# A change to a kernel

A Trainium2 kernel in Tile. Each change is traced through the code before it is run; then its result is given, and at the end why.

## The inputs

From the reference program:

~~~python
D_MODEL = 1024
BATCH = 1
SEQ = 512
DEPTH = 2
GRID_W = 64
CTX_LEN = 256
HEAD_DIM = 64
H_ATT = 6
H_KV = 2
H_RET = 4
H_SSD = 6
SSD_GROUPS = 2
SSD_STATE = 128
SSD_CONV = 5
D_ATT = H_ATT * HEAD_DIM
D_KV = H_KV * HEAD_DIM
D_RET = H_RET * HEAD_DIM
D_SSD = H_SSD * HEAD_DIM
D_XBC = D_SSD + 2 * SSD_GROUPS * SSD_STATE
D_MIX = D_ATT + D_RET + D_SSD
D_FF = 4 * D_MODEL
IN_SPLITS = (D_ATT, D_KV, D_KV, D_RET, D_RET, D_RET, D_RET, D_SSD, D_XBC, 2 * H_SSD)
D_IN = sum(IN_SPLITS)
Q_BLOCK = 128
CHUNK = 128
ROPE_THETA = 10000.0
EPS = 1e-6
F32 = jnp.float32
kernel_name = 'hybrid_parallel_heads_dit_block'
_first_inputs = setup_inputs
_narrow_inputs = setup_inputs
~~~

The reference program's inputs, by name, type and shape:

~~~text
x: float32 [1, 512, 1024]
c: float32 [1, 1024]
ctx: float32 [1, 256, 1024]
c_ctx: float32 [1024]
w_mod: float32 [2, 1024, 6144]
b_mod: float32 [2, 6144]
norm_g: float32 [2, 4, 1024]
w_in: float32 [2, 1024, 2956]
w_out: float32 [2, 1024, 1024]
q_norm_g: float32 [2, 64]
k_norm_g: float32 [2, 64]
ret_decay_logit: float32 [2, 2, 4]
ret_gn_g: float32 [2, 256]
ret_gn_b: float32 [2, 256]
ssd_conv_w: float32 [2, 5, 896]
ssd_conv_b: float32 [2, 896]
ssd_dt_bias: float32 [2, 2, 6]
ssd_a_log: float32 [2, 2, 6]
ssd_d: float32 [2, 6]
ssd_norm_g: float32 [2, 384]
w_ff1: float32 [2, 1024, 4096]
w_ff2: float32 [2, 4096, 1024]
~~~

## The kernel

This version passes the check below. Parts that the changes do not touch are left out, as marked.

~~~python
from contextlib import ExitStack
import numpy as np
import concourse.bass as bass
import concourse.tile as tile
from concourse import mybir
from concourse._compat import with_exitstack
F32 = mybir.dt.float32
F32R = mybir.dt.float32r
F16 = mybir.dt.float16
I32 = mybir.dt.int32
BF16 = mybir.dt.bfloat16
AF = mybir.ActivationFunctionType
# ... lines 13 to 15 left out
DRAM = bass.MemoryType.DRAM
D = 1024
SEQ = 512
CTX = 256
TOK = SEQ + CTX
DEPTH = 2
KC = D // 128
FF = 4 * D
# ... lines 24 to 31 left out
def shape_constants():
# ... lines 33 to 37 left out
    half = 32
    inv = np.float32(THETA) ** (-np.arange(0, half, 2, dtype=np.float32) / np.float32(half))
# ... lines 40 to 57 left out
def run(gen, n=99):
    for _ in range(n):
        if next(gen, 0) == 0:
            break
@with_exitstack
def tile_hybrid_backbone(
# ... lines 64 to 73 left out
    w_out,
# ... lines 75 to 91 left out
):
    nc = tc.nc
    V, S, G, T = nc.vector, nc.scalar, nc.gpsimd, nc.tensor
    def dump(name, ap):
        if dbg is not None and name in dbg:
            nc.sync.dma_start(dbg[name], ap)
    cp = ctx.enter_context(tc.tile_pool(name="cp", bufs=1))
    sm = ctx.enter_context(tc.tile_pool(name="sm", bufs=2))
    wp = ctx.enter_context(tc.tile_pool(name="wp", bufs=1))
    pp = ctx.enter_context(tc.tile_pool(name="pp", bufs=2, space=PSUM))
    dp = ctx.enter_context(tc.tile_pool(name="dp", bufs=1, space=DRAM))
    def pA(shape, name):
        return pp.tile(shape, F32, tag="pa", name=name)
    def pB(shape, name):
        return pp.tile(shape, F32, tag="pb", name=name)
    def pC(shape, name):
        return pp.tile(shape, F32, tag="pc", name=name)
# ... lines 109 to 111 left out
    G.memset(sel, 0.0)
    G.memset(sel[:, 0:4:3], 1.0)
    ones = sel[:, 0:1]
    grp = {}
    for n in (2, 4):
        grp[n] = cp.tile([128, n], F32, name=f"grp{n}")
        G.memset(grp[n], 0.0)
        for g in range(n):
            G.memset(grp[n][g * 128 // n : (g + 1) * 128 // n, g : g + 1], 1.0)
    epsc = cp.tile([128, 1], F32, name="epsc")
    G.memset(epsc, EPS)
# ... lines 123 to 126 left out
    def rsqrt(y, xin, n, use):
# ... lines 128 to 133 left out
        for _ in range(3):
# ... lines 135 to 140 left out
    def rsqrt_mean(y, ssum, use, D=D, n=1):
        h = sm.tile([128, n], F32, tag=f"mh_{use}", name="rm_h", bufs=3 if n == 1 else 1)
        t = sm.tile([128, n], F32, tag=f"mt_{use}", name="rm_t", bufs=3 if n == 1 else 1)
        S.activation(t, ssum, AF.Sqrt, scale=1.0 / D, bias=epsc)
        V.tensor_scalar(h, ssum, -0.5 / D, -0.5 * EPS, ALU.mult, ALU.add)
# ... lines 146 to 168 left out
    def wraw(src, shape, name):
        r = wp.tile([128, 1024], F32, tag="wr", name=f"wr_{name}", bufs=3)
        v = r[:, : shape[1] * shape[2]].rearrange("p (a b) -> p a b", a=shape[1])
        for s_ap, c0, n0 in src:
            nc.sync.dma_start(v[:, :, c0 : c0 + n0], s_ap)
        return v
    def wunit(src, shape, name, lo_eng=None, pool=None):
        h = (pool or wp).tile([128, 2144 if pool is None else 2048], F32R, tag="wh", name=f"wh_{name}", bufs=2 if name[:2] == "o1" and pool else 1 if pool else 3)
        l = (pool or wp).tile([128, 2144 if pool is None else 2048], F32R, tag="wl", name=f"wl_{name}", bufs=2 if name[:2] == "o1" and pool else 1 if pool else 3)
        A, n = shape[1], shape[2]
        hv = h[:, : A * n].rearrange("p (a b) -> p a b", a=A)
        lv = l[:, : A * n].rearrange("p (a b) -> p a b", a=A)
        step = min(A, 1024 // n)
        for a0 in range(0, A, step):
            an = min(step, A - a0)
            r = wraw(src(a0, an), (128, an, n), f"{name}_{a0}")
            S.activation(hv[:, a0 : a0 + an], r, AF.Copy)
            (lo_eng or V).tensor_tensor(lv[:, a0 : a0 + an], r, hv[:, a0 : a0 + an].bitcast(F32), ALU.subtract)
        return hv, lv
    def wcols(w, k0, cols):
        return lambda a0, an: [(krows(w, k0 + a0, an, c, n), o, n) for c, o, n in cols]
    def krows(w, k0, kn, c0, cn):
        return w[k0 * 128 : (k0 + kn) * 128, c0 : c0 + cn].rearrange("(k p) n -> p k n", p=128)
# ... lines 192 to 194 left out
    cps = pC([128, 16], "cps")
# ... lines 196 to 198 left out
    S.activation(craw, cps, AF.Copy, scale=0.5)
    S.activation(cth, craw, AF.Tanh)
    csil = cp.tile([128, KC, 2], F32, name="csil")
    V.scalar_tensor_tensor(csil.rearrange("p k v -> p v k"), cth.rearrange("p (v k) -> p v k", v=2), 1.0,
                           craw.rearrange("p (v k) -> p v k", v=2), ALU.add, ALU.mult)
    chl = cp.tile([128, KC, 4], F32R, name="chl")
    V.tensor_copy(chl[:, :, 0:4:2], csil)
    V.tensor_tensor(chl[:, :, 1:4:2], csil, chl[:, :, 0:4:2].bitcast(F32), ALU.subtract)
    grow = [dp.tile([2, 2, D], F32, name=f"grow{l}") for l in range(DEPTH)]
    pcol = [cp.tile([128, R_END], F32, name=f"pcol{l}") for l in range(DEPTH)]
    abc = [cp.tile([128, 4, KC, 2], F32, name=f"abc{l}") for l in range(DEPTH)]
    def load_pcol(l):
# ... lines 211 to 220 left out
        q = pC([128, R_END], f"pps{l}")
        transpose(q, r)
        S.activation(pcol[l], q, AF.Copy)
        V.tensor_scalar(pcol[l][:, R_CW : R_CB + 7], pcol[l][:, R_CW : R_CB + 7], 0.5, None, ALU.mult)
    def mod_cols(l, sec, q, nrow):
# ... lines 226 to 229 left out
        else:
            o = pC([128, 4, nrow], f"mps{l}_{sec}")
            for k in range(4):
                transpose(o[:, k, :], q[:, k * 128 : (k + 1) * 128])
        t = sm.tile([128, 2, 4], F32, tag="mc_t", name=f"mc{l}_{sec}")
# ... lines 235 to 239 left out
        else:
            u = sm.tile([128, 4, 4], F32, tag="mc_u", name=f"mu{l}_{sec}")
            S.activation(u, o, AF.Copy)
# ... lines 243 to 251 left out
        else:
            V.tensor_tensor(t, t, bc(gcol, 1, 2), ALU.mult)
            o = pC([8, 128], f"gps{l}_{sec}")
            transpose(o, t.rearrange("p s k -> p (s k)"))
            r = sm.tile([R_END, 128], F32, tag="prow", name=f"grow{l}_{sec}", bufs=1)[:8]
            S.activation(r, o, AF.Copy)
# ... lines 258 to 260 left out
    def mod_exact(l, sec, raw, row):
        q = pB([2, 512], f"mq{l}_{sec}")
        for k in range(KC):
            v = raw(f"m{l}_{sec}_{k}")
            nc.sync.dma_start(v, w_mod[l, k * 128 : (k + 1) * 128, sec * 512 : (sec + 1) * 512])
            T.matmul(q, csil[:, k, :], v, start=k == 0, stop=k == KC - 1)
            yield
        r = row([2, 512], f"mr{l}_{sec}")
        S.activation(r, q, AF.Copy)
        mod_cols(l, sec, r, 2)
    def mod_whole(l, sec, row):
        q = pB([2, 512], f"mq{l}_{sec}")
        for u in range(4):
            r = wraw(wcols(w_mod[l], 0, [(sec * 512, 0, 512)])(2 * u, 2), (128, 2, 512), f"m{l}_{sec}_{u}")
            for k in range(2):
                T.matmul(q, csil[:, 2 * u + k, :], r[:, k], start=u + k == 0, stop=u + k == 4)
            if u == 3:
                r = row([2, 512], f"mr{l}_{sec}")
                S.activation(r, q, AF.Copy)
            yield
        mod_cols(l, sec, r, 2)
    def mod_split(l, sec, row):
        q = pB([4, 512], f"mq{l}_{sec}")
        for u in range(4):
            if u % 2 == 0:
                hu, lu = wunit(wcols(w_mod[l], 2 * u, [(sec * 512, 0, 512)]), (128, 4, 512), f"m{l}_{sec}_{u}", G)
            h, lo = hu[:, 2 * (u % 2) : 2 * (u % 2) + 2], lu[:, 2 * (u % 2) : 2 * (u % 2) + 2]
            for k in range(2):
                for w in (h, lo):
                    T.matmul(q, chl[:, 2 * u + k, :], w[:, k, :], start=(u == 0 and k == 0 and w is h),
                             stop=(u == 3 and k == 1 and w is lo))
            if u == 3:
                r = row([4, 512], f"mr{l}_{sec}")
                S.activation(r, q, AF.Copy)
            yield
        mod_cols(l, sec, r, 4)
    def mod_sums(l, sec, acc, raw=None):
        for k in range(KC):
            if raw:
                r = raw(f"m{l}_{sec}_{k}")
                nc.sync.dma_start(r, w_mod[l, k * 128 : (k + 1) * 128, sec * 512 : (sec + 1) * 512])
            else:
                if k % 2 == 0:
                    r2 = wraw(wcols(w_mod[l], 0, [(sec * 512, 0, 512)])(k, 2), (128, 2, 512), f"m{l}_{sec}_{k}")
# ... lines 305 to 311 left out
            yield
        yield
        q = pB([128, 4, 2], f"mq{l}_{sec}")
# ... lines 315 to 318 left out
    def cond_cols(n):
        m = 128 // n
        K = D // m
        r = sm.tile([R_END, 128], F32, tag="prow", name="crow_g", bufs=1)
        for s, src in enumerate((c[0], c_ctx)):
            for g in range(n):
                nc.sync.dma_start(r[s * K : (s + 1) * K, g * m : (g + 1) * m], src.rearrange("(k p) -> k p", p=m))
        q = pC([128, 2 * K], "cps_g")
# ... lines 327 to 329 left out
        S.activation(a, q, AF.Copy, scale=0.5)
# ... lines 331 to 333 left out
    def mod_groups(secs, acc, cs):
        n = len(secs)
        m = 128 // n
        for k in range(D // m):
            if k % 2 == 0:
                r2 = wp.tile([128, 1024], F32, tag="wr", name=f"wr_mg{secs[0][0]}_{secs[0][1]}_{k}", bufs=3).rearrange(
                    "p (a b) -> p a b", a=2)
                for g, (l, sec) in enumerate(secs):
# ... lines 342 to 349 left out
            yield
        yield
        q = pB([128, 2, 4, n], f"mq{secs[0][0]}_{secs[0][1]}")
# ... lines 353 to 355 left out
        r = sm.tile([128, 2, 4, n], F32, tag="mg_r", name=f"mg{secs[0][0]}_{secs[0][1]}", bufs=1)
        S.activation(r, q, AF.Copy)
        for g, (l, sec) in enumerate(secs):
            mod_cols(l, sec, r[:, :, :, g].rearrange("p s k -> p k s"), 2)
            yield
    def gate_row(pool, l, which, stream):
        g = pool.tile([128, D], F32, tag="gate", name=f"gr{l}{which}{stream}")
        nc.sync.dma_start(g, grow[l][which, stream].partition_broadcast(128))
        return g
    def norm_stat(src, junk, root=True):
        ss = sm.tile([128, 1], F32, tag="nss", name="nss", bufs=3)
        rs = sm.tile([128, 1], F32, tag="nrs", name="nrs", bufs=3)
        S.activation(junk, src, AF.Square, accum_out=ss)
# ... lines 369 to 371 left out
        V.tensor_scalar(ss, ss, 1.0 / D, EPS, ALU.mult, ALU.add)
        rsqrt(rs, ss, 1, "x")
        return rs
    def modulate(q, xv, tt, l, which, hT, lo_eng=None, ks=(0, KC), cut=KC // 2):
        st = 0 if tt < 4 else 1
        for k in range(*ks):
            A = abc[l][:, 2 * which, k, st : st + 1]
# ... lines 379 to 383 left out
        hi, lo = hT
        kk = slice(*ks)
        S.activation(hi[:, tt, kk], xv[:, kk], AF.Copy)
        (lo_eng or V).tensor_tensor(lo[:, tt, kk], xv[:, kk], hi[:, tt, kk].bitcast(F32), ALU.subtract)
    def norm_tile(src, xh, tt, l, which, hT, lo_eng=None, half_bank=None):
        rs = norm_stat(src, xh)
        S.activation(xh, src, AF.Copy, scale=rs)
        if half_bank:
            q = [half_bank([128, 4, 128], f"nps{j}") for j in range(2)]
            q = [q[k // 4][:, k % 4, :] for k in range(KC)]
        else:
            q = pA([128, KC, 128], "nps")
            q = [q[:, k, :] for k in range(KC)]
        for k in range(KC):
            transpose(q[k], xh[:, k * 128 : (k + 1) * 128])
        modulate(q, xh.rearrange("p (k t) -> p k t", k=KC), tt, l, which, hT, lo_eng)
    def mm3(o, a, b, first, last):
        T.matmul(o, a[0], b[0], start=first, stop=False)
        T.matmul(o, a[0], b[1], start=False, stop=False)
        T.matmul(o, a[1], b[0], start=False, stop=last)
    xmid = [dp.tile([TOK, D], F32, name=f"xmid{l}") for l in range(DEPTH)]
    xend = dp.tile([TOK, D], F32, name="xend")
    def rows(ap, tt):
        return ap[tt * 128 : (tt + 1) * 128, :]
    def x_in(l, tt):
        if l == 0:
            return rows(x[0], tt) if tt < 4 else rows(xctx[0], tt - 4)
        return rows(xend, tt)
    def tiles(pool, name, n=6):
        return (pool.tile([128, n, KC, 128], F32R, tag="bigh", name=f"{name}_h"),
                pool.tile([128, n, KC, 128], F32R, tag="bigl", name=f"{name}_l"))
    def big(pool, name, ntok=TOK):
        return (pool.tile([128, KC, ntok], F32R, tag="bigh", name=f"{name}_h"),
                pool.tile([128, KC, ntok], F32R, tag="bigl", name=f"{name}_l"))
    def kv_unit(l):
        return wunit(wcols(w_in[l], 0, [(KA, 0, 256), (DT0, 256, 12)]), (128, 8, 268), f"kv{l}")
    def xbc_unit(l, js, eng=None):
        n = 128 * len(js)
        return wunit(wcols(w_in[l], 0, [(XBC + js[0] * 128, 0, n)]), (128, 8, n), f"xbc{l}{js[0]}", eng)
    def mixers(l, mp, hT, alloc_mix, kvw=None):
        wc = l < DEPTH - 1
        NQ = 6 if wc else 4
# ... lines 426 to 428 left out
        n9 = lambda shape, name, dt=F32: mp.tile(shape, dt, tag="n9", name=f"{name}{l}", bufs=2)
# ... lines 430 to 440 left out
        qad = dp.tile([TOK, 384], F32, name=f"qad{l}")
        kad = dp.tile([TOK, 128], F32, name=f"kad{l}")
        vad = dp.tile([TOK, 128], F32, name=f"vad{l}")
        qrd = dp.tile([TOK, 256], F32, name=f"qrd{l}")
        krd = dp.tile([TOK, 256], F32, name=f"krd{l}")
        vrd = dp.tile([TOK, 256], F32, name=f"vrd{l}")
        sgd = dp.tile([TOK, 256], F32, name=f"sgd{l}")
        szd = dp.tile([TOK, 384], F32, name=f"szd{l}")
        ssdd = dp.tile([TOK, 384], F32, name=f"ssdd{l}")
        attd = dp.tile([384, TOK], F32, name=f"attd{l}")
# ... lines 451 to 453 left out
        hh, hl = hT
        def tm_group(name, n, cols, nt, consume, banks=(pB,), us=None):
            us = us or [wunit(wcols(w_in[l], 4 * u, cols), (128, 4, n), f"{name}{l}{u}", G if name == "qa" else None) for u in range(2)]
            for tt in range(nt):
                q = banks[tt % len(banks)]([128, 512], f"{name}p{l}{tt}")
                for k in range(KC):
                    u, i = divmod(k, KC // len(us))
                    mm3(q[:, :n], (hh[:, tt, k, :], hl[:, tt, k, :]), (us[u][0][:, i, :], us[u][1][:, i, :]), k == 0, k == KC - 1)
                consume(tt, q)
                yield
        def stage(n, name):
            return mp.tile([128, 512], F32, tag="st", name=f"st_{name}{l}", bufs=3)[:, :n]
        def rope(st, t, nh):
            t2 = s1([128, 384], "rp")[:, : nh * 64]
            sv = sinv[:, t].rearrange("p (x d) -> p x d", x=2)
            G.tensor_tensor(v4(t2)[:, :, :, 0:16], v4(st)[:, :, :, 16:32], bc(sv[:, :, 0:16], 1, nh), ALU.mult)
            G.tensor_tensor(v4(t2)[:, :, :, 16:32], v4(st)[:, :, :, 0:16], bc(sv[:, :, 16:32], 1, nh), ALU.mult)
            G.tensor_tensor(v3(st), v3(st), bc(cosv[:, t], 1, nh), ALU.mult)
            G.tensor_tensor(st, st, t2, ALU.add)
        def qk_norm(q, st, t, nh, goff, ms=None):
            n = nh * 64
            late = ms is not None
# ... lines 476 to 480 left out
            S.activation(st, q, AF.Copy)
            V.tensor_reduce(ms, v3(sq), AX.X, ALU.add)
            G.tensor_tensor(v3(st), v3(st), bc(par[:, goff : goff + 64], 1, nh), ALU.mult)
            if t < 4:
                rope(st, t, nh)
            if not late:
                V.tensor_scalar(ms, ms, 1.0 / 64, EPS, ALU.mult, ALU.add)
                rsqrt(rs, ms, nh, "qk")
                G.tensor_tensor(v3(st), v3(st), bc(rs, 2, 64), ALU.mult)
# ... lines 490 to 492 left out
        def c_kv(t, q):
            if t % 3 == 0 and l == 0:
                kvr[t // 3] = kvt[:, t : t + 3, :]
            elif t % 3 == 0:
                kvr[t // 3] = wp.tile([128, D], F32, tag="wr", name=f"kvr{l}{t}", bufs=3)[:, 0:768].rearrange(
                    "p (t c) -> p t c", t=3)
            S.activation(kvr[t // 3][:, t % 3, :], q[:, 0:256], AF.Copy)
            V.tensor_tensor(dtr[:, t, :], q[:, 256:268], par[:, P_DTB : P_DTB + 12], ALU.add)
        run(tm_group("kv", 268, [(KA, 0, 256), (DT0, 256, 12)], 6, c_kv, (pB, pC), kvw[:1]))
        if l:
            for i in range(2):
                G.tensor_copy(kvt[:, 3 * i : 3 * i + 3], kvr[i])
                kvr[i] = kvt[:, 3 * i : 3 * i + 3]
        def kv_post():
            for i in range(2):
                ts = slice(3 * i, 3 * i + 3)
# ... lines 509 to 517 left out
                for h in range(2):
                    k = kv[:, :, h, :]
                    G.tensor_tensor(k, k, bc(par[:, P_KG : P_KG + 64], 1, 3), ALU.mult)
                    G.tensor_tensor(k, k, bc(rs[:, :, h], 2, 64), ALU.mult)
# ... lines 522 to 524 left out
        def mod_secs(*secs):
            if l == 0:
                for s in secs:
                    yield from (mod_whole if s in (6,7,8,9,) else mod_split)(0, s, lambda shape, name: mp.tile([128, 512], F32, tag="fcol", name=name)[: shape[0]])
        def chain(*gens):
            for g in gens:
                yield from g
# ... lines 532 to 539 left out
        frow = u3([128, TOK], "frow", F32R)
        def decays():
# ... lines 542 to 546 left out
            G.memset(fcol, 0.0)
            q = pC([128, 3, 72], f"cum{l}")
# ... lines 549 to 552 left out
            for o in (0, 32):
                S.activation(fcol[:, :, o : o + 6], qc6[:, 0, :, 0:6], AF.Copy)
                S.activation(fcol[:, :, o + 6 : o + 12], qc6[:, 1, :, 6:12], AF.Copy)
# ... lines 556 to 561 left out
            G.memset(frow[64:128].bitcast(F32), 0.0)
            q = pA([64, TOK], f"frp{l}")
            for t in range(6):
                transpose(q[:, t * 128 : (t + 1) * 128], fcol[:, t, :])
            S.activation(frow[0:64], q, AF.Copy)
# ... lines 567 to 572 left out
        def conv_chunk(j):
            on = wc or j < 5
            h, lo = cwu[j]
# ... lines 576 to 578 left out
            G.memset(cin[:, 0:2], 0.0)
            G.memset(cin[:, 514:518], 0.0)
            if on:
                G.memset(cin[:, 774:776], 0.0)
            for c0, t0, t1 in ((2, 0, 512), (518, 512, 768))[: 2 if on else 1]:
                q = pB([128, 512], f"xbc{l}{j}{t0}")[:, : t1 - t0]
                qv = q.rearrange("p (t c) -> p t c", c=128)
                ts = slice(t0 // 128, t1 // 128)
                for k in range(KC):
                    mm3(qv, (h[:, k, :], lo[:, k, :]), (hh[:, ts, k, :], hl[:, ts, k, :]), k == 0, k == KC - 1)
                S.activation(cin[:, c0 : c0 + t1 - t0], q, AF.Copy)
# ... lines 590 to 602 left out
            if j < 5:
                q = pA([128, 6, 128], f"xt{l}{j}")
# ... lines 605 to 607 left out
                S.activation(o, q, AF.Copy)
        for js in ((3, 4), (5, 6), (0, 1), (2,)):
            h, lo = kvw[1] if js[0] == 3 and len(kvw) > 1 else xbc_unit(l, js)
            for i, j in enumerate(js):
                cwu[j] = (h[:, :, i * 128 : (i + 1) * 128], lo[:, :, i * 128 : (i + 1) * 128])
# ... lines 613 to 619 left out
        def ssd_mask(g):
            q = pA([128, 6, 128], f"G{l}{g}")
# ... lines 622 to 627 left out
        def ssd_head_a(h):
# ... lines 629 to 631 left out
            for d in range(2):
                r = 6 * d + h
                qf = pA([128, 6, 128], f"F{l}{h}{d}")
# ... lines 635 to 646 left out
            G.tensor_tensor(tb[:, :NQ], gf[:, 1, :NQ], bc(dtv[:, :NQ, 6 + h], 2, 128), ALU.mult)
            for t in range(NQ):
                V.scalar_tensor_tensor(tb[:, t, :], gf[:, 0, t, :], dtv[:, t, h : h + 1], tb[:, t, :], ALU.mult, ALU.add)
            G.tensor_tensor(tb[:, :NQ], tb[:, :NQ], a[:, :NQ], ALU.mult)
            mats[h] = tb
        def ssd_head_b(h):
            o = 64 * (h % 2)
            xc = slice((h // 2) * 128, (h // 2 + 1) * 128)
            for t0, t1 in ((0, 4), (4, 6))[: 2 if wc else 1]:
                q = pC([128, t1 - t0, 128], f"yi{l}{h}{t0}")
# ... lines 657 to 662 left out
        def ssd_state(i):
            for d in range(2):
                t = orders[d][i]
                st = sst[d]
                hs = slice(6 * d, 6 * d + 6)
# ... lines 668 to 671 left out
                if i > 0 and (wc or t < 4):
                    q = pC([128, 6, 64], f"in{l}{d}{i}")
# ... lines 674 to 680 left out
                if i < 5:
                    q = pC([128, 6, 64], f"ds{l}{d}{i}")
# ... lines 683 to 685 left out
                    if i == 0:
                        S.activation(st, q, AF.Copy)
# ... lines 688 to 693 left out
        G.memset(qss, 1.0)
        def c_qa(t, q):
            st = stage(384, f"qa{t}")
            qk_norm(q[:, 0:384], st, t, 6, P_QG, qss[:, t, :])
            nc.sync.dma_start(tv(qad)[:, t, :], st)
        def c_krv(t, q):
            st = stage(512, f"krv{t}")
            S.activation(st, q, AF.Copy)
# ... lines 702 to 705 left out
        def c_qg(t, q):
            st = stage(512, f"qg{t}")
            th = s1([128, 384], f"th{t}")[:, 0:256]
            S.activation(st[:, 0:256], q[:, 0:256], AF.Copy)
            S.activation(th, q[:, 256:512], AF.Tanh, scale=0.5)
            S.activation(st[:, 256:512], q[:, 256:512], AF.Copy, scale=0.5)
# ... lines 712 to 716 left out
        def c_z(t, q):
            st = stage(384, f"zt{t}")
            hz = s1([128, 384], f"zh{t}")
            S.activation(st, q[:, 0:384], AF.Tanh, scale=0.5)
            S.activation(hz, q[:, 0:384], AF.Copy, scale=0.5)
            V.scalar_tensor_tensor(st, st, 1.0, hz, ALU.add, ALU.mult)
            nc.sync.dma_start(tv(szd)[:, t, :], st)
        fill = chain(tm_group("qa", 384, [(QA, 0, 384)], NQ, c_qa), tm_group("z", 384, [(Z0, 0, 384)], NQ, c_z))
# ... lines 725 to 728 left out
        for h in range(6):
            run(fill, nf[2 * h])
            if h < 5:
                ssd_head_a(h + 1)
            run(fill, nf[2 * h + 1])
            ssd_state(h)
            if h == 0:
                for t in range(NQ):
                    (G, V)[t % 2].tensor_tensor(v3(y_tok[:, t]), v3(xs_tok[:, t]), bc(par[:, P_SD : P_SD + 6], 2, 64), ALU.mult)
            ssd_head_b(h)
        run(fill)
        ssq = sm.tile([128, 6], F32, tag="ssq", name=f"ssq{l}")
        rq = sm.tile([128, 6], F32, tag="rqs", name=f"rqs{l}")
        G.memset(ssq, 1.0)
        for t in range(NQ):
# ... lines 744 to 746 left out
            G.tensor_tensor(yv, yv, sz, ALU.mult)
# ... lines 748 to 750 left out
        for t in range(NQ):
            S.activation(y_tok[:, t, :], y_tok[:, t, :], AF.Copy, scale=rq[:, t : t + 1])
        nc.sync.dma_start(tv(ssdd, NQ), y_tok[:, :NQ, :])
        def dup_T(d, h, nt, nm):
# ... lines 755 to 757 left out
            q = pA([128, TOK], f"dT{nm}{l}")
# ... lines 759 to 761 left out
        def stack_k(d, h, nm):
            q = dup_T(d, h, 6, f"k{nm}")
            k1 = u3([128, TOK], f"k1{nm}", F32R)
            S.activation(k1, q, AF.Copy, scale=0.125)
            V.scalar_tensor_tensor(k1[64:128], q[64:128], 0.125, k1[64:128].bitcast(F32), ALU.mult, ALU.subtract)
            return k1
        def split_q(d, h, nm):
            q = dup_T(d, h, NQ, f"q{nm}")
            qh = u3([128, TOK], f"qh{nm}", F32R)
            ql = u3([128, TOK], f"ql{nm}", F32R)
            S.activation(qh[:, :NT], q, AF.Copy)
# ... lines 773 to 778 left out
        S.activation(vat[:, :, :, 0:64], vr4, AF.Copy)
# ... lines 780 to 788 left out
        def att_head(h):
# ... lines 790 to 795 left out
            main, other = (slice(64, 128), slice(0, 64)) if odd else (slice(0, 64), slice(64, 128))
            for tp in range(NQ // 2):
                k0, nk = (0, 6) if tp < 2 else (4, 2)
                PT = [m6([128, 2, 3, 256], f"PT{h}{tp}{i}", F32R) for i in range(2 if nk == 6 else 1)]
                for t in (2 * tp, 2 * tp + 1):
                    qc = slice(t * 128, (t + 1) * 128)
                    q = pA([128, nk * 128], f"s{l}{h}{t}")
# ... lines 803 to 813 left out
                    if t % 2:
                        S.activation(pf, pf, AF.Copy, scale=den[:, t : t + 1])
                    else:
                        V.tensor_scalar(pf, pf, den[:, t : t + 1], None, ALU.mult)
                    dc = slice((t % 2) * 128, (t % 2 + 1) * 128)
                    for i in range(len(PT)):
                        n = min(nk, 3)
                        q2 = pC([128, n, 128], f"pt{l}{h}{t}{i}")
                        for kt in range(n):
                            transpose(q2[:, kt, :], p[:, 3 * i + kt, :])
                        S.activation(PT[i][:, 0, :n, dc], q2, AF.Copy)
                        V.tensor_tensor(PT[i][:, 1, :n, dc], q2, PT[i][:, 0, :n, dc].bitcast(F32), ALU.subtract)
                o = pC([128, 256], f"pv{l}{h}{tp}")
# ... lines 827 to 831 left out
                S.activation(f, o[other], AF.Copy)
                V.tensor_tensor(f, f, o[main], ALU.add)
                nc.sync.dma_start(attd[h * 64 : (h + 1) * 64, tp * 256 : (tp + 1) * 256], f)
                yield
# ... lines 836 to 846 left out
        S.activation(g128, lgc, AF.Exp, scale=128.0)
# ... lines 848 to 859 left out
        def ret_prep(h):
# ... lines 861 to 866 left out
            G.tensor_tensor(kw, dup[0], bc(bc(kwt[:, h], 1, 6), 3, 64), ALU.mult)
            ps = []
            for dd, nm in zip(dup, "kq"):
                q = pA([128, TOK], f"dT{nm}r{h}{l}")
                for t in range(NQ):
                    transpose(q[:, t * 128 : (t + 1) * 128], dd[:, t].rearrange("p a b -> p (a b)"))
                ps.append(q)
            kT, qT = (u3([128, TOK], f"{nm}T{h}")[0:64] for nm in "kq")
            q2 = u3([128, TOK], f"q2{h}")
            S.activation(kT[:, :NT], ps[0][0:64, :NT], AF.Copy, scale=0.125)
            S.activation(qT[:, :NT], ps[1][0:64, :NT], AF.Copy)
# ... lines 878 to 881 left out
        def ret_head(h):
# ... lines 883 to 890 left out
            for t0, t1 in ((0, 4), (4, 6))[: 2 if wc else 1]:
                q = pC([128, t1 - t0, 128], f"rs{l}{h}{t0}")
                for t in range(t0, t1):
                    ts = slice(t * 128, (t + 1) * 128)
                    T.matmul(q[:, t - t0], kT[:, ts], qT[:, ts], start=True, stop=True)
                V.tensor_tensor(R[:, t0:t1], q, bc(W[:, 0:128], 1, t1 - t0), ALU.mult)
            ds = pC([128, 6, 64], f"rd{l}{h}")
            for t in range(6):
                T.matmul(ds[:, t], kw[:, t].rearrange("p a b -> p (a b)"), v[:, t], start=True, stop=True)
            yield
            st = mp.tile([128, 6, 64], F32, tag=f"S{h % 2}", name=f"rst{l}{h}")
            for d, t in ((0, 4), (1, 5))[: 2 if wc else 0]:
                G.memset(st[64 * d : 64 * d + 64, t], 0.0)
            for i in range(5):
                for d in range(2):
                    hp = slice(64 * d, 64 * d + 64)
# ... lines 907 to 911 left out
            yield
            y = pB([128, 6, 64], f"ry{l}{h}")
            for t in range(NQ):
                T.matmul(y[:, t], R[:, t], v[:, t], start=True, stop=False)
                T.matmul(y[:, t], q2[:, t * 128 : (t + 1) * 128], st[:, t], start=False, stop=True)
                if t % 2:
                    yield
            sq = t3([128, 6, 64], f"dsq{h}")[:, :NQ]
            var = sm.tile([128, 6], F32, tag="var", name=f"var{l}{h}")[:, :NQ]
            rs = sm.tile([128, 6], F32, tag="grs", name=f"grs{l}{h}")[:, :NQ]
            S.activation(sq, y[:, :NQ], AF.Square)
            V.tensor_reduce(var, sq, AX.X, ALU.add)
            if True and h == 3:
                rsqrt_mean(rs, var, "gn", 64, NQ)
            else:
                V.tensor_scalar(var, var, 1.0 / 64, EPS, ALU.mult, ALU.add)
                rsqrt(rs, var, NQ, "gn")
            d = ry[pr][:, :NQ, h % 2, :]
            V.tensor_tensor(d, y[:, :NQ], bc(rs, 2, 64), ALU.mult)
            V.tensor_tensor(d, d, gs[h][0], ALU.mult)
            V.tensor_tensor(d, d, gs[h][1], ALU.add)
            if h % 2:
                put_tok(3 + pr, ry[pr].rearrange("p t h d -> p t (h d)")[:, :NQ])
        def ret_gain(h):
            hs = slice(h * 64, (h + 1) * 64)
            gb = s1([128, 2, 64], f"gb{h}")
            for i, ap in enumerate((ret_gn_g[l], ret_gn_b[l])):
                nc.sync.dma_start(gb[:, i], ap[hs].partition_broadcast(128))
            a, b = (ryt[h % 2][:, c : c + 384].rearrange("p (t d) -> p t d", d=64)[:, :NQ] for c in (768, 1152))
            nc.sync.dma_start(a, tv(sgd, NQ)[:, :, hs])
            G.tensor_tensor(b, a, bc(gb[:, 1], 1, NQ), ALU.mult)
            G.tensor_tensor(a, a, bc(gb[:, 0], 1, NQ), ALU.mult)
            gs[h] = (a, b)
        def centre_v(h):
            v = vrr[:, :, h * 64 : (h + 1) * 64]
            mu = sm.tile([128, 6], F32, tag="mu", name=f"mu{l}{h}")
            V.tensor_reduce(mu, v, AX.X, ALU.add)
            V.tensor_scalar(mu, mu, 1.0 / 64, None, ALU.mult)
            V.tensor_tensor(v, v, bc(mu, 2, 64), ALU.subtract)
        def put(kc, q, scale=None, lo_eng=None):
            hi = mh[:, kc, :NT]
            S.activation(hi, q, AF.Copy, scale=1.0 if scale is None else scale)
            if scale is None:
                (lo_eng or V).tensor_tensor(ml[:, kc, :NT], q, hi.bitcast(F32), ALU.subtract)
            else:
                V.scalar_tensor_tensor(ml[:, kc, :NT], q, scale, hi.bitcast(F32), ALU.mult, ALU.subtract)
        def put_tok(kc, f):
            q = pA([128, TOK], f"sT{l}{kc}")
            for t in range(NQ):
                transpose(q[:, t * 128 : (t + 1) * 128], f[:, t, :])
            put(kc, q[:, :NT], None if kc < 5 else pcol[l][:, R_SG + kc - 5 : R_SG + kc - 4])
        def put_ssd(j):
            f = t3([128, 6, 128], f"fr{j}")
            nc.sync.dma_start(f[:, :NQ], tv(ssdd, NQ)[:, :, j * 128 : (j + 1) * 128])
            put_tok(5 + j, f)
        def put_att(j):
            f = t3([128, TOK], f"fa{j}")
            nc.sync.dma_start(f[:, :NT], attd[j * 128 : (j + 1) * 128, :NT])
            put(j, f[:, :NT], None, G)
        fill = chain(tm_group("krv", 512, [(KR, 0, 512)], 6, c_krv),
                     tm_group("qg", 512, [(QR, 0, 256), (GR, 256, 256)], NQ, c_qg), mods_gen)
        att_prep(0)
        for h in range(6):
            if h < 5:
                att_prep(h + 1)
            else:
                ret_decay(0)
            for _ in att_head(h):
                run(fill, 1)
        mixT = alloc_mix()
        mh, ml = mixT
        vrr = m6([128, 6, 256], "vrr")
        nc.sync.dma_start(vrr, tv(vrd))
# ... lines 985 to 998 stand in the diff
                centre_v(h + 1)
            for i, _ in enumerate(ret_head(h)):
# ... lines 1001 to 1040 stand in the diff
            if tt in (0, 4):
# ... lines 1042 to 1059 stand in the diff
        geng = geng or V
        junk = pool.tile([128, 512], F32, tag="junk", name="junk", bufs=2)
# ... lines 1062 to 1067 stand in the diff
            geng.tensor_tensor(t[:, hv[j]], o[j], gate[:, hv[j]], ALU.mult)
        V.tensor_tensor(ss[:, 0:1], ss[:, 0:1], ss[:, 1:2], ALU.add)
        rsqrt_mean(rs, ss[:, 0:1], "o")
        for cs in hv if hT is None and tt == SEQ // 128 - 1 else (slice(0, D),):
            V.scalar_tensor_tensor(xt[:, cs], t[:, cs], rs, xt[:, cs], ALU.mult, ALU.add)
            nc.sync.dma_start(xdst[:, cs], xt[:, cs])
        if hT is not None:
            norm_tile(xt, t, tt, nl, nwhich, hT, eng, half_bank)
    def load_w1(l, b, v, eng=None):
        return wunit(wcols(w_ff1[l], 0, [(b * 512 + v * 256, 0, 256)]), (128, 8, 256), f"f{l}{b}{v}", eng)
    def ff1_part(q, h2T, w, fc, t0, t1):
        hh, hl = h2T
        wh, wl = w
        fs = slice(fc * 128, (fc + 1) * 128)
        ts = slice(t0 // 128, t1 // 128)
        qv = q[:, t0:t1].rearrange("p (t c) -> p t c", c=128)
        for k in range(KC):
            mm3(qv, (wh[:, k, fs], wl[:, k, fs]), (hh[:, ts, k, :], hl[:, ts, k, :]), k == 0, k == KC - 1)
    def ff_begin(l, h2T):
        w = load_w1(l, 0, 0)
        if l < DEPTH - 1:
            q = [pA([128, TOK], f"f1{l}00{fc}") for fc in range(2)]
            for fc in range(2):
                ff1_part(q[fc], h2T, w, fc, 0, 512)
            return (w,), q
        w = (w, load_w1(l, 0, 1))
        q = [pA([128, 2, 512], f"f1{l}0{i}") for i in range(2)]
        q = [q[i // 2][:, i % 2] for i in range(4)]
        for i in range(2):
            ff1_part(q[i], h2T, w[i // 2], i % 2, 0, 256)
        return w, q
    def ff_phase(l, fp, h2T, pre, alloc_next):
        wc = l < DEPTH - 1
        NQ = 6 if wc else 4
        NT = NQ * 128
        kvw = []
        acc = [fp.tile([128, D], F32, tag="acc", name=f"acc{l}{t}", bufs=NQ) for t in range(NQ)]
        NB = FF // 512
        w1, qpre = pre
        secs = [[(0, 10), (0, 11)]] + [[(1, s + i) for i in range(4)] for s in range(0, 12, 4)] if wc else []
        ga = lambda m, s: fp.tile([128, 2, 512], F32, tag="ga", name=f"ga{m}_{s}", bufs=2)
        cs = {n: cond_cols(n) for n in (2, 4)} if wc else None
        mods_gen = (y for s in secs for y in mod_groups(s, ga(*s[0]), cs[len(s)]))
        for b in range(NB):
            if wc and b == 1:
                load_pcol(l + 1)
            uu = []
            for v in range(2):
                w = (w1[v] if v < len(w1) else load_w1(l, 0, 1)) if b == 0 else w1 if v == 0 else load_w1(l, b, 1)
                for fc in range(2):
                    if b == 0 and 2 * v + fc < len(qpre):
                        q = qpre[2 * v + fc]
                        spans = ((512, 768),) if wc else ((256, 512),)
                    else:
                        q = pA([128, TOK], f"f1{l}{b}{v}{fc}")
                        spans = ((0, 512), (512, 768)) if wc else ((0, 512),)
                    for t0, t1 in spans:
                        ff1_part(q, h2T, w, fc, t0, t1)
                    uh = fp.tile([128, NT], F32R, tag="uh", name=f"uh{l}", bufs=4)
                    ul = fp.tile([128, NT], F32R, tag="ul", name=f"ul{l}", bufs=4)
                    r = fp.tile([128, D], F32, tag="xt", name=f"r{l}", bufs=3)[:, :NT]
                    S.activation(r, q[:, :NT], AF.Relu)
                    G.tensor_tensor(r, r, r, ALU.mult)
                    V.tensor_copy(uh, r)
                    V.tensor_tensor(ul, r, uh.bitcast(F32), ALU.subtract)
                    uu.append((uh, ul))
                    run(mods_gen, 3 if b else 1)
            w2 = [wunit(wcols(w_ff2[l], b * 4 + v * 2, [(0, 0, 1024)]), (128, 2, 1024), f"g{l}{b}{v}", G if b == 0 and l in (1,) and v == 0 else None) for v in range(2)]
# ... lines 1136 to 1138 left out
            def ff2(tt, fpart):
                cols = slice(tt * 128, (tt + 1) * 128)
                if tt not in qs:
                    qs[tt] = [P([128, 512], f"f2{l}{b}{tt}{half}") for half, P in enumerate((pB, pC))]
                for half in range(2):
                    ns = slice(half * 512, (half + 1) * 512)
                    for f in fpart:
                        mm3(qs[tt][half], (uu[f][0][:, cols], uu[f][1][:, cols]),
                            (w2[f // 2][0][:, f % 2, ns], w2[f // 2][1][:, f % 2, ns]), f == 0, f == 3)
            for tt in range(NQ):
# ... lines 1149 to 1152 left out
                for half in range(2):
                    ns = slice(half * 512, (half + 1) * 512)
                    if b == 0:
                        V.tensor_copy(acc[tt][:, ns], qs[tt][half])
                    else:
                        V.tensor_tensor(acc[tt][:, ns], acc[tt][:, ns], qs[tt][half], ALU.add)
                if tt == 2 and b < NB - 1:
                    w1 = load_w1(l, b + 1, 0)
                elif wc and b == NB - 1 and tt == 2:
                    kvw.append(kv_unit(l + 1))
                run(mods_gen, 1)
                if wc and b == NB - 1 and tt == 5:
                    kvw.append(xbc_unit(l + 1, (3, 4), G))
                if wc and b == NB - 1 and tt == 0:
                    run(mods_gen, 999)
                if b == NB - 1:
# ... lines 1169 to 1171 left out
                    dst = rows(xend, tt) if wc else rows(out[0], tt)
                    sandwich(fp, (acc[tt][:, 0:512], acc[tt][:, 512:1024]), g2, rows(xmid[l], tt), dst, tt, l + 1, 0,
                             hTn if wc else None, G if tt < NQ - 1 else V, 3, None, G if not wc and tt < NQ - 1 else V)
        return (hTn, kvw) if wc else None
    pars = {}
    def load_par(l):
        pars[l] = cp.tile([128, P_END], F32, tag="par", name=f"par{l}")
        for o, n, ap in (
            (P_QG, 64, q_norm_g[l]),
            (P_KG, 64, k_norm_g[l]),
            (P_DTB, 12, dt_bias[l].rearrange("a b -> (a b)")),
            (P_AL, 12, a_log[l].rearrange("a b -> (a b)")),
            (P_RD, 8, ret_decay[l].rearrange("a b -> (a b)")),
            (P_SD, 6, ssd_d[l]),
        ):
            nc.sync.dma_start(pars[l][:, o : o + n], ap.partition_broadcast(128))
    def start(mp, hT):
        raws = [lambda name, tag=tag, n=n: mp.tile([128, 776], F32, tag=tag, name=name, bufs=n)[:, :512]
                for tag, n in (("u3", 6), ("t3", 4))]
        acc = mp.tile([128, 1536], F32, tag="m6", name="acc_m", bufs=3)[:, :1024].rearrange("p (s n) -> p s n", s=2)
        def weave(a, b):
            for _ in a:
                next(b, None)
                yield
            yield from b
        row = lambda shape, name: mp.tile([128, 512], F32, tag="fcol", name=name)[: shape[0]]
        def gens():
            yield from mod_exact(0, 0, raws[0], row)
            yield from weave(mod_exact(0, 2, raws[0], row), mod_sums(0, 1, acc, raws[1]))
            yield from mod_exact(0, 3, raws[1], row)
        gemv = gens()
        kvw = []
        big9 = [mp.tile([128, 2304], F32, tag="n9", name=f"x9{i}", bufs=2) for i in range(2)]
        big6 = [mp.tile([128, 1536], F32, tag="m6", name=f"x6{i}", bufs=3) for i in range(2)]
        xT = [b[:, o : o + D] for b, o in ((big9[0], 0), (big9[0], D), (big9[1], 0), (big9[1], D), (big6[0], 0), (big6[1], 0))]
        ss = sm.tile([128, 6], F32, tag="xss", name="xss", bufs=1)
        rs = sm.tile([128, 6], F32, tag="xrs", name="xrs", bufs=1)
        for tt in range(6):
            nc.sync.dma_start(xT[tt], x_in(0, tt))
        for tt in range(6):
            junk = pA([128, D], f"xj{tt}")
            S.activation(junk, xT[tt], AF.Square, accum_out=ss[:, tt : tt + 1])
        V.tensor_scalar(ss, ss, 1.0 / D, EPS, ALU.mult, ALU.add)
        rsqrt(rs, ss, 6, "x")
        for tt in range(6):
            S.activation(xT[tt], xT[tt], AF.Copy, scale=rs[:, tt : tt + 1])
        for i in range(99):
            if next(gemv, 0) == 0:
                break
            if i == 1:
                load_pcol(0)
            if i == 16:
                kvw.append(kv_unit(0))
            if i >= 7 and (i - 7) % 2 == 0 and i < 7 + 6 * 2:
                tt = (i - 7) // 2
                q = pA([128, KC, 128], f"xps{tt}")
                for k in range(KC):
                    transpose(q[:, k, :], xT[tt][:, k * 128 : (k + 1) * 128])
                qf = q.rearrange("p k t -> p (k t)")
                S.activation(xT[tt][:, 0:512], qf[:, 0:512], AF.Copy)
                (S.activation(xT[tt][:, 512:1024], qf[:, 512:1024], AF.Copy) if False else V.tensor_copy(xT[tt][:, 512:1024], qf[:, 512:1024]))
        for h in range(2):
            for tt in range(6):
                xv = xT[tt].rearrange("p (k t) -> p k t", k=KC)
                modulate([xv[:, k, :] for k in range(KC)], xv, tt, 0, 0, hT, None, (4 * h, 4 * h + 4), 4 * h + 2)
        load_par(0)
        return kvw
    L = ExitStack()
    pa = L.enter_context(tc.tile_pool(name="pa", bufs=1))
    hT = tiles(pa, "h0")
# ... lines 1242 to 1248 stand in the diff
    with tc.tile_pool(name="c0", bufs=1) as cpool:
        pre = wout_phase(0, cpool, mixT, h2T)
    L.close()
    dump("h20", h2T[0].bitcast(F32))
    load_par(1)
    with tc.tile_pool(name="f0", bufs=1) as fp:
        hT, kvw = ff_phase(0, fp, h2T, pre, lambda: tiles(pr, "h1"))
# ... lines 1256 to 1262 stand in the diff
    with tc.tile_pool(name="c1", bufs=1) as cpool:
        pre = wout_phase(1, cpool, mixT, h2T)
    R.close()
    with tc.tile_pool(name="f1", bufs=1, side="right") as fp:
        ff_phase(1, fp, h2T, pre, None)
    L.close()
_INS = ["x", "c", "ctx", "c_ctx", "w_mod", "b_mod", "norm_g", "w_in", "w_out", "q_norm_g", "k_norm_g",
        "ret_decay_logit", "ret_gn_g", "ret_gn_b", "ssd_conv_w", "ssd_conv_b", "ssd_dt_bias", "ssd_a_log",
        "ssd_d", "ssd_norm_g", "w_ff1", "w_ff2"]
def kernel(**inputs):
    import concourse.bacc as bacc
    from concourse.bass_utils import run_bass_kernel_spmd
    nc = bacc.Bacc("TRN2", target_bir_lowering=False, num_devices=1)
    arrays = {f"in_{n}_dram": np.ascontiguousarray(np.asarray(inputs[n])) for n in _INS}
    cst, rel = shape_constants()
    arrays["cst_dram"] = cst
    arrays["rel_dram"] = rel
    aps = [nc.dram_tensor(n, a.shape, mybir.dt.from_np(a.dtype), kind="ExternalInput").ap() for n, a in arrays.items()]
    o = nc.dram_tensor("out_0_dram", (1, SEQ, D), F32, kind="ExternalOutput").ap()
    with tile.TileContext(nc) as tc:
        tile_hybrid_backbone(tc, *aps, o)
    r = run_bass_kernel_spmd(nc, [arrays], core_ids=[0])
    return r.results[0]["out_0_dram"]
~~~

## The check

Each version is built for the chip and then run in the instruction-level simulator with its race detector on. The run must end, and the outputs must be finite and agree with the reference within bounds. A version can fail by a data race, a semaphore race, a deadlock, NaN or inf, wrong values, a read of memory that it has not written, or a refusal by the build. The simulator fills memory that was never written with NaN and refuses most reads of bytes that still belong to an earlier tile. Tile gives a tile its slot at its first write; tiles of one tag take their slots in the order in which the code first writes them, while other ready work may be reordered; a deadlock over slots is found when the kernel is built.

## Change 1, to the kernel above

~~~diff
--- before.py
+++ after.py
@@ -985,14 +985,9 @@
         ret_prep(0)
         centre_v(0)
         ryt = [m6([128, 1536], f"ry{i}") for i in range(2)]
-        puts = [lambda j=j: put_ssd(j) for j in range(3)] + [lambda j=j: put_att(j) for j in range(3)]
-        wpre = None
-        wo = iter(())
+        wo = wout_begin(l, mixT, stage, [lambda j=j: put_ssd(j) for j in range(3)] + [lambda j=j: put_att(j) for j in range(3)])
+        next(wo)
         for h in range(4):
-            if h == (3, 2)[l] and l in (0,1,):
-                wpre = wout_units(l, (0,))
-            if h == (3, 3)[l] and wpre:
-                wo = wout_begin(l, mixT, wpre, 6)
             if h < 3:
                 ret_decay(h + 1)
                 ret_prep(h + 1)
@@ -1001,40 +996,45 @@
                 run(fill, 5)
                 if i == 1:
                     ret_gain(h)
-                if i in (0,2) and puts:
-                    puts.pop(0)()
                 run(wo, 2)
         run(fill)
         run(wo)
-        return mixT, wpre
-    WO_ORDER = [5, 6, 7, 0, 1, 2, 3, 4]
-    def wout_unit(l, half, u, pool=None):
-        return wunit(wcols(w_out[l], 4 * u, [(half * 512, 0, 512)]), (128, 4, 512), f"o{l}{half}{u}", None, pool)
-    def wout_units(l, halves):
-        us = {(half, u): wout_unit(l, half, u) for half in halves for u in ((1, 0) if half == 0 else (1,))}
-        return us, [None, None], [0, 0]
-    def wout_part(mixT, us, q, half, k, cols, first, last):
+        return mixT
+    WO_FIRST = ((5, 6), (7, 0), (1, 2))
+    WO_LAST = (3, 4)
+    opd = [dp.tile([TOK, D], F32, name=f"opd{l}") for l in range(DEPTH)]
+    def wout_unit(l, ks):
+        src = lambda a0, an: [(krows(w_out[l], ks[a0], 1, 0, D), 0, D)]
+        return wunit(src, (128, 2, D), f"o{l}{ks[0]}")
+    def wout_part(mixT, w, q, i, k, cols, half, first, last):
         mh, ml = mixT
-        h, lo = us[half, k // 4]
-        mm3(q, (mh[:, k, cols], ml[:, k, cols]), (h[:, k % 4, :], lo[:, k % 4, :]), first, last)
-    def wout_begin(l, mixT, pre, n):
-        us, q, done = pre
-        for i in range(n):
-            half, j = divmod(i, 6)
-            if i == 0:
-                t = pA([128, 2, 512], f"op{l}0")
-                q[:] = [t[:, 0], t[:, 1]]
-            wout_part(mixT, us, q[half], half, WO_ORDER[j], slice(0, 128), j == 0, False)
-            done[half] = j + 1
-            yield
+        h, lo = w
+        ns = slice(half * 512, (half + 1) * 512)
+        mm3(q, (mh[:, k, cols], ml[:, k, cols]), (h[:, i, ns], lo[:, i, ns]), first, last)
+    def wout_begin(l, mixT, stage, puts):
+        NQ = 6 if l < DEPTH - 1 else 4
+        us = []
+        for n, ks in enumerate(WO_FIRST):
+            us.append(wout_unit(l, ks))
+            for _ in ks:
+                puts.pop(0)()
+        yield
+        for tt in range(NQ):
+            cols = slice(tt * 128, (tt + 1) * 128)
+            for half in range(2):
+                q = pB([128, 512], f"ob{l}{tt}{half}")
+                for u, ks in enumerate(WO_FIRST):
+                    for i, k in enumerate(ks):
+                        wout_part(mixT, us[u], q, i, k, cols, half, u + i == 0, u + i == 3)
+                    if u == 1:
+                        yield
+                o = stage(512, f"ob{tt}{half}")
+                S.activation(o, q, AF.Copy)
+                nc.sync.dma_start(rows(opd[l], tt)[:, half * 512 : (half + 1) * 512], o)
+                yield
     def wout_phase(l, cpool, mixT, h2T):
         NQ = 6 if l < DEPTH - 1 else 4
-        mixT, wpre = mixT
-        us, q0, done = wpre or ({}, [None, None], [0, 0])
-        for half in range(2):
-            for u in (1, 0):
-                if (half, u) not in us:
-                    us[half, u] = wout_unit(l, half, u, cpool if half == 1 and (u == 0 or l == 1) else None)
+        w = wout_unit(l, WO_LAST)
         for tt in range(NQ):
             cols = slice(tt * 128, (tt + 1) * 128)
             st = 0 if tt < 4 else 1
@@ -1042,18 +1042,17 @@
                 g1 = gate_row(cpool, l, 0, st)
             q = []
             for half in range(2):
-                d = done[half] if tt == 0 else 0
-                q.append(q0[half] if tt == 0 and q0[0] is not None else (pB, pC)[tt % 2]([128, 512], f"op{l}{half}{tt}"))
-                for i in range(d, KC):
-                    wout_part(mixT, us, q[half], half, WO_ORDER[i], cols, i == 0, i == KC - 1)
+                q.append((pB, pC)[tt % 2]([128, 512], f"op{l}{half}{tt}"))
+                for i, k in enumerate(WO_LAST):
+                    wout_part(mixT, w, q[half], i, k, cols, half, i == 0, i == 1)
             last = tt == NQ - 1
             if last:
                 pre = ff_begin(l, h2T)
-            sandwich(cpool, q, g1, x_in(l, tt), rows(xmid[l], tt), tt, l, 1, h2T, V, 2, pC if last else None)
+            sandwich(cpool, q, g1, x_in(l, tt), rows(xmid[l], tt), tt, l, 1, h2T, V, 2, pC if last else None, V if last else G, rows(opd[l], tt))
         for i in range(2, len(pre[1])):
             ff1_part(pre[1][i], h2T, pre[0][i // 2], i % 2, 0, 256)
         return pre
-    def sandwich(pool, o, gate, xsrc, xdst, tt, nl, nwhich, hT, eng, bufs=2, half_bank=None, geng=None):
+    def sandwich(pool, o, gate, xsrc, xdst, tt, nl, nwhich, hT, eng, bufs=2, half_bank=None, geng=None, part=None):
         xt = pool.tile([128, D], F32, tag="xt", name="xt", bufs=bufs)
         t = pool.tile([128, D], F32, tag="tt", name="tt", bufs=bufs)
         nc.sync.dma_start(xt, xsrc)
@@ -1062,6 +1061,11 @@
         ss = sm.tile([128, 2], F32, tag="oss", name="oss", bufs=3)
         rs = sm.tile([128, 1], F32, tag="ors", name="ors", bufs=3)
         hv = (slice(0, 512), slice(512, 1024))
+        if part is not None:
+            nc.sync.dma_start(t, part)
+            for j in range(2):
+                V.tensor_tensor(t[:, hv[j]], t[:, hv[j]], o[j], ALU.add)
+            o = [t[:, hv[j]] for j in range(2)]
         for j in range(2):
             S.activation(junk, o[j], AF.Square, accum_out=ss[:, j : j + 1])
         for j in range(2):
@@ -1242,7 +1246,7 @@
     with tc.tile_pool(name="m0", bufs=1, side="right") as mp:
         kvw = start(mp, hT)
         mixT = mixers(0, mp, hT, lambda: big(pa, "mix0"), kvw)
-    dump("mix0", mixT[0][0].bitcast(F32))
+    dump("mix0", mixT[0].bitcast(F32))
     R = ExitStack()
     pr = R.enter_context(tc.tile_pool(name="pr", bufs=1, side="right"))
     h2T = tiles(pr, "h20")
@@ -1256,7 +1260,7 @@
     dump("h1", hT[0].bitcast(F32))
     with tc.tile_pool(name="m1", bufs=1) as mp:
         mixT = mixers(1, mp, hT, lambda: big(pr, "mix1", SEQ), kvw)
-    dump("mix1", mixT[0][0].bitcast(F32))
+    dump("mix1", mixT[0].bitcast(F32))
     L = ExitStack()
     pa = L.enter_context(tc.tile_pool(name="pa1", bufs=1))
     h2T = tiles(pa, "h21", 4)
~~~

### Trace

**Step 1. Hunks in order.**
- Hunk 1 (mixers tail): `puts`, `wpre` and the per-head triggers go. `wo = wout_begin(l, mixT, stage, [...])` and `next(wo)` run before `ret_head(0)`. Touches wh/wl/wr (3 slots each), t3, pa, mixT chunks 5, 6, 7, 0, 1, 2.
- Hunk 2: units become pairs of k chunks over all 1024 columns. New DRAM tiles `opd`. `wout_begin` uses pb and tag st. `wout_phase` uses one wh/wl unit and pb/pc.
- Hunk 3: the `sandwich` call gains geng and part.
- Hunk 4: `sandwich` loads `part` into `t`, adds PSUM, and rebinds `o`.
- Hunks 5 and 6: the dumps index `mixT[0]`.

**Step 2. Names and the first `next(wo)`.** `WO_FIRST`, `WO_LAST` and `opd` are assigned in the enclosing body before `mixers(0, ...)` is called, so the closures resolve. `stage` is defined inside `mixers` with tag "st", bufs=3, and `run(wo)` finishes before `return mixT`, while `mp` is open. In the first trip, ks=(5,6) pops put_ssd(0) and put_ssd(1), writing chunks 5 and 6. Then (7,0) pops put_ssd(2) and put_att(0). Then (1,2) pops put_att(1) and put_att(2). Six pops meet six entries. Every chunk `wout_begin` reads has been put.

**Step 3. Weight layout.** `wunit(src, (128, 2, D))` gives step = min(2, 1024//1024) = 1. Trips a0=0 and a0=1 each call `src(a0, 1)`, which yields `krows(w_out[l], ks[a0], 1, 0, D)`, shape [128,1,1024]. `wraw` gives 1*1024 columns of its 1024. The hi tile holds 2048 of 2144 floats. For ks=(7,0), slot i=0 holds rows 896..1023 and i=1 rows 0..127, and `wout_part` takes `h[:, i, ns]` with k from the same enumeration. The name "o15" with pool None gives bufs=3. Nothing is mismatched.

**Step 4. Accumulation flags.** In `wout_begin`, u+i runs 0,1,1,2,2,3, so start falls only on chunk 5 and stop only on chunk 2. In `wout_phase`, i=0 starts and i=1 stops over chunks 3 and 4. All eight chunks are covered once. Could a yield between u=1 and u=2 let another group clear this bank's bits? The PSUM page says a first_mm clears one whole bank in its quadrants. Each pb tile has one bank to itself, and other live tiles own other banks. The sum survives.

**Step 5. Source data of the moved puts.** put_att(2) reads attd rows 256..383, from heads 4 and 5. All six `att_head` generators have ended by then, and each writes with `nc.sync.dma_start(attd[...], f)` on a tracked DRAM tile. put_ssd reads `ssdd`, written long before. The bigh tag has one slot in `pa`, so mixT's first write must wait for hT's last reader. For l=0 the attention part gives 18 `run(fill, 1)` calls; krv takes 6 and qg 6. For l=1 there are 12 calls against 6+4. Thus no reader of hT is written after the puts.

**Step 6. Slots wh/wl.** The three `us` units fill all three slots and stay live until the last `ob` matmul. Does anything written between them and that matmul ask for a fourth? `ret_head` and `ret_prep` show no `wunit`. The krv and qg weights are already released by the counts above. The remaining user is `fill`'s `mods_gen`, live only for l=0. After krv and qg it has had six nexts. `mod_whole`, chosen for sections 6 to 9, uses wr, pb, fcol and pC and calls no `wunit`. `mod_split` would call `wunit`; if one of its calls came here, it would wait on `us[0]`, while later pb and wr tiles queue behind it. Which sections `mods_gen` carries, and whether it was advanced earlier, stands in left-out lines. The printed lines do not show a split section left over, so this remains a risk, not a finding.

**Step 7. pb traffic.** pb has two slots. During `ret_head`, y may be open over three yields, `mod_whole` holds one q over three, and the wo q is open over one yield. Can these wait in a circle? `mod_whole` needs wr tiles, each released by its own matmuls, and one fcol row. y needs R, st, q2 and v, all produced without pb. The wo q needs `us` and mixT, already written, then a "st" slot freed by its DMA. A tile waiting for a slot waits on a group whose own inputs need no later pb tile. With mods on 6 to 9, no cycle forms.

**Step 8. t3, m6 and pa.** The puts take six t3 tiles one after another, each released by its own transposes or hi/lo split. ret_prep(0)'s live tiles stay held meanwhile; how many use t3 is left out. In the earlier order ret_prep(1) also stood before the first put, so more of them were potentially live. m6 holds `vrr` and two `ryt`, and the puts add none. Each `put_ssd` pa tile is consumed by S and V at once.

**Step 9. Yield count.** `wout_begin` yields 1+4*NQ: 25 or 17. `run(wo, 2)` is called per ret yield and `run(wo)` drains the rest. All opd rows 0..NQ*128-1 in both halves are written.

**Step 10. `wout_phase` slots.** `w` takes a fourth wh tile and waits for `us[0]`, whose readers are all written earlier. At the last tile, `ff_begin` asks for one unit (l=0) or two (l=1); with `w` that is at most three. The last tt is 5 or 3, odd, so q takes both pc slots, and `half_bank=pC` needs them back. The two V adds in `sandwich` are their only readers and precede the transposes in data order, so they return. `ff_begin`'s pa tiles read h2T tiles 0..3, or 0..1, already written.

**Step 11. `sandwich` operands.** `nc.sync.dma_start(t, part)` reads opd[l] rows into [128,1024]; Tile tracks that write-to-read across DRAM. The V add takes one PSUM input and one SBUF input, within the one-PSUM limit that the Trainium skill's PSUM page states. Afterwards `o` is SBUF `t`. With geng=G, `geng.tensor_tensor(t, o[j], gate)` touches no PSUM, which is the legality question for GpSimd. Squares of `o[j]` are read by S before `t` is overwritten, and that hazard is tracked. The argument order matches the signature: bufs 2, half_bank, geng, part. `ff_phase` passes no part and keeps its old path.

**Step 12. Values and space.** t = (chunks 5,6,7,0,1,2) + (3,4), joined by one fp32 add per element on V. The statistic is taken on the full sum, before the gate. cpool loses its wh/wl tiles, mp gains no tag, and opd lives in DRAM. SBUF does not grow.

**Step 13. Weighing.** The arithmetic, flags, names and engine rules close. The riskiest new access is the full wh ring held through `ret_head` beside `mods_gen`; what closes it in the printed code is `mod_whole if s in (6,7,8,9,)`, provided sections 4 and 5 are finished by then. Failing that, the build would meet a slot deadlock first. The forecast is a pass, with deadlock as the main alternative.

Verdict before the run: it passes the check (chance of passing: 71 in 100).

### Result

The version deadlocked.

~~~text
DeadlockException: Deadlock detected!
Tile rst02_4784 (needed by I-4785, InstMemset from kernel.py::903) is waiting for a slot of tag 'S0' of pool 'm0' (bufs=1); all of that tag's slots are held by rst00_4244.
Tile rst03_4878 (needed by I-4879, InstMemset from kernel.py::903) is waiting for a slot of tag 'S1' of pool 'm0' (bufs=1); all of that tag's slots are held by rst01_4557.
Tile wh_m0_5_2_4172 (needed by I-4176, InstActivation from kernel.py::185) is waiting for a slot of tag 'wh' of pool 'wp' (bufs=3); all of that tag's slots are held by wh_o01_4101, wh_o05_4044, wh_o07_4076.
Tile W20_4482 (needed by I-4483, InstTensorScalarPtr from kernel.py::855) is waiting for a slot of tag 'n9' of pool 'm0' (bufs=2); all of that tag's slots are held by W00_3790, W10_4119.
Tile ob000_4222 (needed by I-4223, InstMatmult from kernel.py::401) is waiting for a slot of tag 'pb' of pool 'pp' (bufs=2); all of that tag's slots are held by mq0_5_3950, mq0_6_4209.
Tile wr_m0_7_1_4276 (needed by I-4277, InstDMACopy from kernel.py::173) is waiting for a slot of tag 'wr' of pool 'wp' (bufs=3); all of that tag's slots are held by wr_m0_5_2_0_4174, wr_m0_5_2_2_4178, wr_m0_7_0_4272.
If the tiles on a line above must be live at the same time, raise bufs= for their tag or give some of them another tag.
  line 1286, in kernel: with tile.TileContext(nc) as tc:
~~~

## Trying a fix

Step 6 left this open as a risk. For l=0 the attention loop makes 18 `run(fill, 1)` calls; krv and qg take 12. The other six likely run section 4 (four) and u=0, 1 of section 5. `next(wo)` then writes the units wh_o05, wh_o07 and wh_o01, filling wh (bufs=3). Only afterwards does `run(fill, 5)` write wh_m0_5_2. It waits for a unit, whose last readers are ob matmuls; ob000 waits for pb, held by mq0_5 and mq0_6. mq0_5 needs wh_m0_5_2, which closes the circle. The wr, n9, S0 and S1 lines queue behind it. The early `next(wo)` set this off. Section 5's last two matmul groups must be written before the units; draining them there keeps the ring and the precision path.

~~~diff
--- before.py
+++ after.py
@@ -987,4 +987,5 @@
         ryt = [m6([128, 1536], f"ry{i}") for i in range(2)]
         wo = wout_begin(l, mixT, stage, [lambda j=j: put_ssd(j) for j in range(3)] + [lambda j=j: put_att(j) for j in range(3)])
+        run(fill, 2)
         next(wo)
         for h in range(4):
~~~

Two nexts write u=2 and u=3 of section 5, so its last wh reader and the copy out of mq0_5 precede the o units. Sections 6 to 9 use `mod_whole`, without wh. For l=1 `fill` should be empty, so the call does nothing. The new phase leaves ry, a mod group and ob competing for two pb slots, but the open groups can finish without a later pb tile. Left-out section order and a hidden second fault remain. Chance of passing: 80 in 100.

The patched version passed the check.

The run confirms that draining two more nexts of `fill` before `next(wo)` cures the fault for the check; the patched version was not run on a chip. It writes section 5's last two groups before the o units instead of between the yields of `ret_head(0)`. That "Section 5's last two matmul groups must be written before the units" is too strong: of the two only u=2 calls `wunit`. A drain of one next was not run. Section 4 going first remains a reading of left-out lines.

## Why change 1 failed

As the check states, tiles of one tag take slots in the order of their first writes; a slot stays held until its tile's last access. A weight tile that an open group still needs therefore has to be written before units that fill its tag and whose release waits on that group. The second `pb` slot stays held by the same order: `mr0_6` has tag `fcol` and comes after `mr0_5`, so the copy out of `mq0_6` waits for section 5 too. Before the change `wout_units` for l=0 came at h=3, after three heads of `run(fill, 5)`, and took two units.

On a chip. The build stops while the instructions are being ordered, so no program exists and nothing reaches a chip.

On a chip. The build stops while the instructions are being ordered, so no program exists and nothing reaches a chip.

The trace in hindsight. Step 6 reached the place and let it go: "The printed lines do not show a split section left over". Its count of six nexts is right, but it was never set against the four yields of `mod_split`: if the sections run in order, six is one section plus two trips, so a second split section stands half done at `next(wo)`.

The printed code also shows which sections remain. `start` handles 0 to 3 and `ff_phase` handles 10 and 11 through `secs`, so 4 to 9 are left for `mod_secs`, and 4 and 5 take `mod_split`. That both had been advanced far enough earlier was assumed.

Step 7 then built on "With mods on 6 to 9, no cycle forms", a premise that the messages refute, since `wh_m0_5_2` waits behind the o units. Its claim that a waiting tile depends on a group whose inputs need no later `pb` tile fails for section 5, whose weights wait for the `ob` matmuls. Step 13 named the right condition and the deadlock but still preferred the pass. The yield counts in step 9 and the flags in step 4 recount correctly.

To carry over. When a change moves long-lived tiles of a full tag ahead of a partly run generator, divide the nexts already given by the yields per section and see whether any remaining trip asks for that same tag while the release of the long-lived tiles waits on it.
